# A change to a kernel

A Trainium2 kernel in raw Bass. Each change is traced through the code before it is run; then its result is given, and at the end why.

## The inputs

From the reference program:

~~~python
D_MODEL = 1024
BATCH = 1
SEQ = 1024
DEPTH = 1
CHUNK = 64
N_META = 16
D_MIX = D_MODEL
D_A = D_MIX // 2
HEAD_A = 64
H_A = D_A // HEAD_A
LORA_W = 64
LORA_A = 64
LORA_G = 128
DECAY_SCALE = math.exp(-0.5)
GN_EPS_A = 64e-5
D_B = D_MIX - D_A
H_B = 4
HEAD_B = D_B // H_B
ROPE_BASE = 10000.0
GN_EPS_B = 1e-5
P_A = 3 * D_A + LORA_W + LORA_A + LORA_G
P_B = 4 * D_B
P_IN = P_A + P_B
N_GROUPS = 4
EXPERTS_PER_GROUP = 8
N_EXPERTS = N_GROUPS * EXPERTS_PER_GROUP
TOP_K = 2
D_EXPERT = 512
MOE_BLOCK = 128
NORM_EPS = 1e-6
kernel_name = 'hybrid_rwkv7_retention_hmoe'
_drawn_inputs = setup_inputs
def setup_inputs(seed: int = 0) -> dict:
    key = jax.random.key(seed)
    ks = iter(jax.random.split(key, 32))
    f32 = jnp.float32
    nrm = lambda shape, scale: jax.random.normal(next(ks), shape, f32) * scale
    D = D_MODEL
    return {
        'x': nrm((BATCH, SEQ, D), 1.0),
        'meta_tokens': nrm((N_META, D), 1.0),
        'norm_mix': 1.0 + nrm((DEPTH, D), 0.02),
        'w_in': nrm((DEPTH, D, P_IN), D ** -0.5),
        'shift_mu': jax.random.uniform(next(ks), (DEPTH, P_A), f32, 0.1, 0.9),
        'decay_w0': jax.random.uniform(next(ks), (DEPTH, D_A), f32, -3.0, 3.0),
        'decay_up': nrm((DEPTH, LORA_W, D_A), 0.5 * LORA_W ** -0.5),
        'iclr_a0': nrm((DEPTH, D_A), 0.5),
        'iclr_up': nrm((DEPTH, LORA_A, D_A), 0.5 * LORA_A ** -0.5),
        'gate_up': nrm((DEPTH, LORA_G, D_A), LORA_G ** -0.5),
        'k_k': 0.85 + nrm((DEPTH, D_A), 0.05),
        'k_a': 1.0 + nrm((DEPTH, D_A), 0.05),
        'r_k': nrm((DEPTH, D_A), 0.1),
        'ln_w_a': 1.0 + nrm((DEPTH, D_A), 0.02),
        'ln_b_a': nrm((DEPTH, D_A), 0.02),
        'gn_w_b': 1.0 + nrm((DEPTH, D_B), 0.02),
        'w_out': nrm((DEPTH, D_MIX, D), D_MIX ** -0.5),
        'norm_ffn': 1.0 + nrm((DEPTH, D), 0.02),
        'router_group_w': nrm((DEPTH, D, N_GROUPS), D ** -0.5),
        'router_group_b': nrm((DEPTH, N_GROUPS), 0.01),
        'router_expert_w': nrm((DEPTH, D, N_EXPERTS), D ** -0.5),
        'router_expert_b': nrm((DEPTH, N_EXPERTS), 0.01),
        'moe_w_gate': nrm((DEPTH, N_EXPERTS, D, D_EXPERT), D ** -0.5),
        'moe_w_up': nrm((DEPTH, N_EXPERTS, D, D_EXPERT), D ** -0.5),
        'moe_w_down': nrm((DEPTH, N_EXPERTS, D_EXPERT, D), D_EXPERT ** -0.5),
        'norm_final': 1.0 + nrm((D,), 0.02),
    }
def setup_inputs(seed=0):
    import zlib
    import numpy as np
    out = dict(_drawn_inputs(seed))
    spreads = {}
    factors = {'k_k': 12.132,
     'ln_w_a': 11.381,
     'ln_b_a': 12.337,
     'gn_w_b': 9.553,
     'router_group_b': 19.445,
     'router_expert_b': 21.707,
     'norm_final': 7.85,
     'norm_ffn': 3.857}
    for name, (base, spread) in spreads.items():
        noise = np.random.default_rng([zlib.crc32(name.encode()), seed]).standard_normal(out[name].shape)
        drawn = base * np.exp(spread * noise) if base else spread * noise
        out[name] = __import__('jax').numpy.asarray(drawn.astype(out[name].dtype))
    for name, factor in factors.items():
        out[name] = (out[name] * factor).astype(out[name].dtype)
    return out
~~~

## The kernel

This version passes the check below. Parts that the changes do not touch are left out, as marked.

~~~python
from contextlib import ExitStack
import math
import numpy as np
import concourse.bass as bass
from concourse import mybir
F32, F32R, I32 = mybir.dt.float32, mybir.dt.float32r, mybir.dt.int32
ACT = mybir.ActivationFunctionType
ALU = mybir.AluOpType
X = mybir.AxisListType.X
P = 128
D = 1024
KD = D // P
SEQ = 1024
N_META = 16
NT = SEQ // P + 1
NTX = SEQ // P
TOK = N_META + SEQ
ROWS = NT * P
C = 64
# ... lines 20 to 23 left out
N_GROUPS, PER_GROUP, NE = 4, 8, 32
NR = N_GROUPS + NE
DE = 512
KE = DE // P
DECAY = math.exp(-0.5)
EXTRA = (2 * SEQ - 1) // P
NBLK = NE + EXTRA
# ... lines 31 to 45 left out
    one = lambda at: np.arange(at, at + P)
# ... lines 47 to 117 left out
def fills():
# ... lines 119 to 127 left out
    return {name: i for i, name in enumerate(order)}
FILL = fills()
# ... lines 130 to 135 stand in the diff
        def sem(name):
            if name not in sems:
# ... lines 138 to 144 stand in the diff
            return stack.enter_context(nc.sbuf_tensor(name, shape, dt))
        scr = lambda name, shape, dt=F32: nc.dram_tensor(name, shape, dt, kind="Internal").ap()
# ... lines 147 to 149 left out
        h2_dram = scr("h2_rows", (SEQ, D))
        u2_dram = scr("u2_rows", (SEQ, D))
        y_dram = scr("y_slots", (NBLK * P, D))
        ps = top.enter_context(nc.psum_tensor("ps", [P, 8, 512], F32))
# ... lines 154 to 161 left out
        def two_names(stack, name, shape, dt, other, other_shape, other_dt=F32):
            at = -(-nc.sbuf_base // 32) * 32
            first = tile(stack, name, shape, dt)
            assert nc.sbuf_base == at + 4 * math.prod(shape[1:])
            return first, nc.alloc_sbuf_tensor_at(other, other_shape, other_dt, offset=at)
# ... lines 167 to 169 left out
        slot_row, count = tile(top, "slot_row", [P, NBLK], I32), tile(top, "count", [P, NE])
        route_consts = tile(top, "route_consts", [P, NROUTE])
        def route_cst(name):
            a, b = ROUTE_AT[name]
            return route_consts[:, a:b]
        slots, weight = tile(top, "slots", [P, 2, NTX], I32), tile(top, "weight", [P, 2, NTX])
        extra = tile(top, "extra", [1, 1 + EXTRA], I32)
        gap = -nc.sbuf_base % 512
# ... lines 178 to 184 stand in the diff
ZEROS_FROM = 4
def project(nc, d, env):
    sem, tile, ps, ident, consts, half, cst = (env[k] for k in ("sem", "tile", "ps", "ident", "consts", "half", "cst"))
    two_names, fm_dram, tm_dram, tm_meta_dram, decay = (env[k] for k in ("two_names", "fm_dram", "tm_dram", "tm_meta_dram", "decay"))
    y_dram = env["y_dram"]
    with ExitStack() as s:
# ... lines 191 to 235 left out
        h_in = [tm[:, 0, :]] + [ap[:, 0:D] for ap in (k, tw, ta, cum, e_neg, kk, k2, b)]
# ... lines 237 to 264 left out
        with nc.Block() as block:
# ... lines 266 to 408 left out
                def high(t):
                    w = N_META if t == 0 else P
                    b_ = 3 + 2 * (t % 2)
                    act.wait_ge(sem("u_turned"), t + 1)
                    act.activation(u_hi[:, :, tile_cols(t)].rearrange("p (a k) t -> p a k t", a=2),
                                   ps[:, b_:b_ + 2, 0:4 * w].rearrange("p a (k t) -> p a k t", k=4),
                                   ACT.Copy).then_inc(sem("u_hi_ready"), 1)
# ... lines 416 to 662 left out
                def low(n):
                    dve.wait_ge(sem("w_hi_ready"), n + 1)
                    dve.tensor_tensor(w_lo[n % 3][:], w_raw[n % 3][:], w_hi[n % 3][:].bitcast(F32), ALU.subtract
                                      ).then_inc(sem("w_lo_ready"), 1)
# ... lines 667 to 874 left out
                dve.wait_ge(sem("consts_loaded"), 16)
# ... lines 876 to 954 left out
            def _(pe):
# ... lines 956 to 1093 left out
                pe.wait_ge(sem("consts_loaded"), 16)
# ... lines 1095 to 1129 left out
                            turn_block(("rv", i - 1), rv[(i - 1) % 2])
# ... lines 1131 to 1136 stand in the diff
        env[k] for k in ("fm_dram", "tm_dram", "tm_meta_dram", "h2_dram", "u2_dram", "y_dram", "half", "logits", "decay"))
# ... lines 1138 to 1143 stand in the diff
            if nc.sbuf_base <= first_at < nc.sbuf_base + 4 * math.prod(shape):
                tile(s, "first_features", [P, (first_at - nc.sbuf_base) // 4 + 4 * len(FM_NAMES) * P + 12 * N_META])
            return tile(s, name, [P, *shape], dt)
# ... lines 1147 to 1149 left out
        assert NTX % 2 == 0 and nc.sbuf_base == weights_at + 2 * 4 * KD * DE
        v_even, gate_bonus, r_even = sb("v_even", DA), sb("gate_bonus", 2, DA), sb("r_even", 4, P)
# ... lines 1152 to 1161 stand in the diff
        z0, m_t = sb("z0", 2, DA), sb("m_t", 2, DA // 2)
# ... lines 1163 to 1165 left out
        memory = [sb(f"memory{i}", DB) for i in range(2)]
        stat = sb("mix_stat", 10, HA)
        both, load = [sb(f"both{i}", NE) for i in range(2)], [sb(f"load{i}", NE) for i in range(2)]
        e_log, pick, top = sb("t_log", NE), sb("t_pick", NE), sb("route_top", 4)
        is_slot, in_slot = [sb(f"is_slot{j}", P) for j in range(2)], [sb(f"in_slot{j}", NE) for j in range(2)]
        slot_sum = sb("slot_sum", NE)
        (m_ld_t, m_ld, m_ak_t, m_l2, m_l2_t, m_l4, m_l4_t, m_l8) = (h2[0:N_META, i * P:(i + 1) * P] for i in range(8))
        m_inv, m_q, m_w = u2[0:N_META, 0:P], u2[0:N_META, P:P + DA], h_in[0:N_META, 0:DA]
        def feat(t, name):
            i = FM_NAMES.index(name) * 4
            rows = r_even[:] if name == "r" and t % 2 == 0 else fm1[:, i:i + 4, :]
            return rows.rearrange("p q t -> p (q t)")
        def toks(t, name):
            i = TM_NAMES.index(name) - TM_NAMES.index("gate")
            if i >= 0:
                return gate_bonus[:, i, :]
            return v_even[:] if name == "v" and t % 2 == 0 else tm[:, TM_NAMES.index(name), :]
# ... lines 1183 to 1202 left out
        with nc.Block() as block:
            @block.sync
            def _(sp):
                def load_fm(t, first, last):
                    cols = slice(N_META + (t - 1) * P, N_META + t * P)
# ... lines 1208 to 1210 left out
                def load_tm(t, first, last):
                    a, b = TM_NAMES.index(first), TM_NAMES.index(last) + 1
                    rows = gate_bonus[:].rearrange("p a c -> p (a c)") if first == "gate" else tm[:, a:b, :].rearrange("p a c -> p (a c)")
# ... lines 1214 to 1217 left out
                def store_h2(n):
                    sp.wait_ge(sem("h2_ready"), 2 * n)
                    sp.dma_start(h2_dram[(n - 1) * P:n * P, :], h2[:]).then_inc(sem("h2_stored"), 16)
                def store_u2(n):
                    sp.wait_ge(sem("u2_ready"), n)
                    sp.dma_start(u2_dram[(n - 1) * P:n * P, :], u2[:]).then_inc(sem("u2_stored"), 16)
# ... lines 1224 to 1267 left out
                        sp.dma_start(first_raw[i][:, k, :], d[name][0][:, k, :]).then_inc(sem("first_weights_loaded"), 16)
                        sp.wait_ge(sem("first_weights_loaded"), 16 * (4 * i + q + 1))
# ... lines 1270 to 1290 left out
                    sp.wait_ge(sem("n_m_done"), t)
# ... lines 1292 to 1299 stand in the diff
            @block.gpsimd
            def _(pool):
# ... lines 1302 to 1311 left out
                for k in range(4):
                    pool.wait_ge(sem("w_out_hi_ready"), k + 1)
                    pool.tensor_tensor(w_lo[:, k, :], w_raw[:, k, :], w_hi[:, k, :].bitcast(F32), ALU.subtract).then_inc(sem("w_out_lo_ready_a"), 1)
                for t in range(2, NT):
                    rstd_a(t - 1)
                    rstd_b(t)
# ... lines 1318 to 1323 stand in the diff
                    act.wait_ge(sem(after), count)
                    act.activation(dst, src, ACT.Copy).then_inc(sem(done), 1)
# ... lines 1326 to 1331 left out
                def mean_square(n):
                    act.wait_ge(sem("h2_ready"), 2 * n)
                    if n > 1:
                        act.wait_ge(sem("u2_stored"), 16 * (n - 1))
                    act.activation(u2[:], h2[:], ACT.Square, scale=D ** -0.5, accum_out=stat[:, 7, 2:3]).then_inc(sem("h2_mean_square"), 1)
# ... lines 1337 to 1390 left out
                act.wait_ge(sem("consts_loaded"), 16)
                for t in range(1, NT):
                    body(t)
# ... lines 1394 to 1399 stand in the diff
                    dve.tensor_tensor(dst, a, b, op).then_inc(sem(done), 1)
# ... lines 1401 to 1435 left out
                def a_variance(n):
# ... lines 1437 to 1441 left out
                    dve.tensor_reduce(stat[:, 1, :], heads(y_sq[:]), X, ALU.add).then_inc(sem("a_sum_sq"), 1)
# ... lines 1443 to 1454 stand in the diff
                    tt(a_lo[:].rearrange("p k t -> p (k t)"), ps[:, 7, :], a_hi[:].rearrange("p k t -> p (k t)").bitcast(F32), ALU.subtract, "a_lo_ready")
                def low_b(t, bank):
                    dve.wait_ge(sem("b_hi_ready"), t)
                    tt(b_lo[:].rearrange("p k t -> p (k t)"), ps[:, bank, :], b_hi[:].rearrange("p k t -> p (k t)").bitcast(F32), ALU.subtract, "b_lo_ready")
# ... lines 1459 to 1472 stand in the diff
                def norm(n):
                    dve.wait_ge(sem("h2_ready"), 2 * n)
                    dve.wait_ge(sem("rstd_h"), n)
                    dve.wait_ge(sem("router_loaded"), 16 * 6)
                    dve.scalar_tensor_tensor(u2[:], h2[:], stat[:, 7, 1:2], gain[:], ALU.mult, ALU.mult).then_inc(sem("u2_ready"), 1)
# ... lines 1478 to 1495 left out
                def choose_group(n):
                    dve.wait_ge(sem("logits_ready"), n)
                    group = pick[:, 0:N_GROUPS]
                    first_of_max(group, top[:, 1:2], logits[:, n - 1, 0:N_GROUPS], route_cst("group_prio"), group)
                    step(dve.tensor_scalar(group, group, BIG, -BIG, ALU.mult, ALU.add))
                    step(dve.tensor_tensor(heads(e_log[:], N_GROUPS), heads(logits[:, n - 1, N_GROUPS:NR], N_GROUPS),
                                           group.unsqueeze(2).to_broadcast([P, N_GROUPS, PER_GROUP]), ALU.add))
# ... lines 1503 to 1524 left out
                def rows(n, bank=6):
                    dve.wait_ge(sem("rows_done"), n)
                    step(dve.tensor_tensor(slot_sum[:], slot_sum[:], ps[:, bank, 128:128 + NE], ALU.add))
# ... lines 1528 to 1694 left out
                dve.wait_ge(sem("consts_loaded"), 16)
# ... lines 1696 to 1699 left out
                    body(t)
# ... lines 1701 to 1728 stand in the diff
                def turn4(bank, src):
                    for j in range(4):
                        tr = pe.transpose(ps[:, bank, j * P:(j + 1) * P], src[:, j * P:(j + 1) * P], ident)
                    return tr
# ... lines 1733 to 1813 left out
                def m_state():
                    pe.wait_ge(sem("m_copies_ready"), M_COPIES["w"])
                    for h in range(HA):
                        a, q, f = h % 2, h // 2, slice(h * C, (h + 1) * C)
                        out_ = ps[a * C:(a + 1) * C, 7, q * C:(q + 1) * C]
# ... lines 1819 to 1829 stand in the diff
                    if n == 1:
# ... lines 1831 to 1837 left out
                def turn_y(n):
# ... lines 1839 to 1841 left out
                    turn4(7, y).then_inc(sem("y_turned"), 1)
                def rwkv_rows_0(n):
                    if n == 1:
                        pe.wait_ge(sem("w_out_lo_ready_a"), 4)
# ... lines 1846 to 1872 stand in the diff
                        mm = pe.matmul(ps[:, bank, 128:128 + NE], is_slot[j][:], in_slot[j][:], start=(j == 0), stop=(j == 1))
                    mm.then_inc(sem("rows_done"), 1)
# ... lines 1875 to 2052 left out
                    mm.then_inc(sem("y1_done"), 1)
                pe.wait_ge(sem("consts_loaded"), 16)
# ... lines 2055 to 2071 stand in the diff
    h2_dram, u2_dram, y_dram, half, logits = (env[k] for k in ("h2_dram", "u2_dram", "y_dram", "half", "logits"))
    hot, e_max, r_of, slot_row, count = (env[k] for k in ("hot", "e_max", "r_of", "slot_row", "count"))
    NTR = NT - 1
    with ExitStack() as outer:
        slots, weight, extra, rows_at = (env[k] for k in ("slots", "weight", "extra", "weights_at"))
        assert nc.sbuf_base == rows_at
        first_lo = [tile(outer, f"{n}_lo0", [P, KD, DE], F32R) for n in ("gate", "up")]
        (gate_lo, gate_raw), (up_lo, up_raw) = (
            zip((first_lo[i], env["first_raw"][i]), two_names(outer, f"{n}_lo1", [P, KD, DE], F32R, f"{n}_raw1", [P, KD, DE]))
            for i, n in enumerate(("gate", "up")))
        down_lo, down_raw = zip(*(two_names(outer, f"down_lo{b}", [P, KE, D], F32R, f"down_raw{b}", [P, KE, D]) for b in range(2)))
        wg_v = d["moe_w_gate"]
        wu_v = d["moe_w_up"]
        wd_v = d["moe_w_down"]
        def one(view, e):
            return (view[e:e + 1] if isinstance(e, int) else view[bass.ds(e, 1)]).rearrange("a p k n -> p (a k) n")
        with ExitStack() as s:
            def sb(name, *shape):
                return tile(s, name, [P, *shape])
            h_at = -(-nc.sbuf_base // 32) * 32
            gate_hi, up_hi = tile(s, "gate_hi", [P, KD, DE], F32R), tile(s, "up_hi", [P, KD, DE], F32R)
            down_hi = tile(s, "down_hi", [P, KE, D], F32R)
            assert NTR * D <= 2 * KD * DE and KE * D <= KD * DE
            h_in = nc.alloc_sbuf_tensor_at("h_last", [P, NTR, D], F32, offset=rows_at)
# ... lines 2096 to 2103 stand in the diff
            act_t, hid = sb("act_t", DE), sb("hid", DE)
            y_out = [sb(f"y_out{b}", D) for b in range(2)]
            more_row = tile(s, "more_row", [P, 1], I32)
# ... lines 2107 to 2135 left out
            def is_first(e):
                return isinstance(e, int) and e == 0
# ... lines 2138 to 2148 stand in the diff
                    def gate_up(e, b):
                        sp.wait_ge(sem("gate_done"), e - 1)
                        sp.dma_start(gate_raw[b][:], one(wg_v, e)).then_inc(sem(f"w_gate_loaded{b}"), 16)
                        sp.wait_ge(sem("up_done"), e - 1)
                        sp.dma_start(up_raw[b][:], one(wu_v, e)).then_inc(sem(f"w_up_loaded{b}"), 16)
                    def down(e, b):
                        sp.wait_ge(sem("down_done"), e - 1)
                        sp.dma_start(down_raw[b][:], one(wd_v, e)).then_inc(sem(f"w_down_loaded{b}"), 16)
# ... lines 2157 to 2167 left out
                        sp.wait_ge(sem("up_done"), n + NE - 1)
# ... lines 2169 to 2175 left out
                    sp.wait_ge(sem("up_done"), NE - 1)
# ... lines 2177 to 2180 left out
                    def residual_again():
                        for t in range(NTR):
                            sp.dma_start(h_in[:, t, :], h2_dram[t * P:(t + 1) * P, :]).then_inc(sem("h_again_loaded"), 16)
                    over_extra(sp, more, early_over, residual_again)
                    sp.sem_inc(sem("more_over"), 1)
                    sp.wait_ge(sem("out_stored"), 16 * NTR)
                @block.gpsimd
                def _(pool):
                    def bring_x(e):
                        if e >= 2:
                            pool.wait_ge(sem("x_turned"), e - 1)
                        pool.indirect_dma_start(x_rows[e % 2][:], None, u2_dram, bass.IndirectOffsetOnAxis(ap=slot_row[:, e:e + 1], axis=0)
                                                ).then_inc(sem(f"x_rows_loaded{e % 2}"), 16)
                    def low(name, e):
                        raw, lo, hi, cut = matrices[name]
                        if name == "down" and e == NE - 1:
                            hi = down_hi_last
# ... lines 2198 to 2206 stand in the diff
                        low("up", e)
# ... lines 2208 to 2212 left out
                    def more(n):
                        pool.wait_ge(sem("x_rows_loaded1"), 16 * NE // 2)
# ... lines 2215 to 2249 left out
                def _(act):
                    def high(name, e, b):
                        raw, lo, hi, cut = matrices[name]
                        if not is_first(e):
                            act.wait_ge(sem(f"{name}_done"), e)
                        act.activation(hi[:], raw[b][:], ACT.Copy).then_inc(sem(f"{name}_hi_ready"), 1)
                    def turned_x(e):
                        act.wait_ge(sem("x_turned"), e + 1)
                        act.activation(x_hi[:], ps[:, 4:6, :].rearrange("p a (k t) -> p (a k) t", t=P), ACT.Copy
                                       ).then_inc(sem("x_hi_ready"), 1)
                    def gated(e):
                        act.wait_ge(sem("gate_done"), e + 1)
# ... lines 2262 to 2266 left out
                    def finish(e, b, n):
# ... lines 2268 to 2272 left out
                        act.dma_start(y_dram[bass.ds(e * P, P), :], y_out[b][:]).then_inc(sem(f"y_stored{b}"), 16)
                    def body(e, b, n, first, last):
# ... lines 2275 to 2282 left out
                        if not last:
                            act.wait_ge(sem(f"w_gate_loaded{1 - b}"), 16 * (n + b + 1))
                            high("gate", e + 1, 1 - b)
# ... lines 2286 to 2296 stand in the diff
                    act.activation(e_ratio[:], e_gap[:], ACT.Exp).then_inc(sem("e_ratio_ready"), 1)
                    run_pairs(act, body, NE)
                    act.wait_ge(sem("w_down_loaded1"), 16 * (NE // 2))
                    act.activation(down_hi_last[:], down_raw[1][:], ACT.Copy).then_inc(sem("down_hi_ready"), 1)
# ... lines 2301 to 2303 left out
                    for c in range(2):
                        cols = slice(c * 512, (c + 1) * 512)
                        act.wait_ge(sem("down_done" if c else "last_half_done"), NE if c else 1)
                        act.activation(y_out[1][:, cols], ps[:, c, :], ACT.Copy).then_inc(sem("y_evacuated" if c else "last_half_out"), 1)
                        act.wait_ge(sem("y_evacuated" if c else "last_half_out"), NE if c else 1)
                        act.dma_start(y_dram[(NE - 1) * P:NE * P, cols], y_out[1][:, cols]).then_inc(sem("y_stored1"), 16)
# ... lines 2310 to 2333 left out
                def _(dve):
                    def low(name, e, b, whole=False):
                        raw, lo, hi, cut = matrices[name]
                        cut = None if whole else cut
                        if name == "down" and isinstance(e, int) and e == NE - 1:
                            hi = down_hi_last
                        dve.wait_ge(sem(f"{name}_hi_ready"), e + 1)
                        dve.tensor_tensor(lo[b][:, :cut, :], raw[b][:, :cut, :], hi[:, :cut, :].bitcast(F32),
                                          ALU.subtract).then_inc(sem(f"{name}_lo_ready"), 1)
                    def turned_x(e):
                        dve.wait_ge(sem("x_hi_ready"), e + 1)
                        dve.tensor_tensor(x_lo[:], ps[:, 4:6, :].rearrange("p a (k t) -> p (a k) t", t=P), x_hi[:].bitcast(F32),
                                          ALU.subtract).then_inc(sem("x_lo_ready"), 1)
                    def turned_hid(e):
                        dve.wait_ge(sem("hid_hi_ready"), e + 1)
                        hi, lo = (x_hi[:, 0:KE, :], x_lo[:, 0:KE, :]) if isinstance(e, int) and e == NE - 1 else (hid_hi[:], hid_lo[:])
# ... lines 2350 to 2357 left out
                        dve.wait_ge(sem("up_done"), e + 1)
# ... lines 2359 to 2376 left out
                    def tt(dst, a, b, op):
                        step(dve.tensor_tensor(dst, a, b, op))
# ... lines 2379 to 2400 left out
                        step(dve.tensor_tensor_scan(more_end[:], cst("ones")[:, 0:NE], more_blocks[:], 0.0, ALU.mult, ALU.add))
# ... lines 2402 to 2512 left out
                def _(pe):
                    def turn_x(e, b):
                        if not is_first(e):
                            pe.wait_ge(sem("x_hi_ready"), e)
                            pe.wait_ge(sem("x_lo_ready"), e)
# ... lines 2518 to 2561 stand in the diff
                    def extra_rows():
                        pe.wait_ge(sem("extra_entries_ready"), 1)
                        for i in range(2 * NTR):
# ... lines 2565 to 2581 stand in the diff
                    pe.wait_ge(sem("x_rows_loaded0"), 16)
                    turn_x(0, 0)
                    run_pairs(pe, body, NE)
                    def more(n):
# ... lines 2586 to 2595 stand in the diff
          'router_expert_w', 'router_expert_b', 'moe_w_gate', 'moe_w_up', 'moe_w_down', 'norm_final']
# ... lines 2597 to 2619 left out
    data = {}
    for name, a in arrays.items():
        data[name] = nc.dram_tensor("in_" + name, a.shape, mybir.dt.from_np(a.dtype), kind="ExternalInput").ap()
# ... lines 2623 to 2626 left out
~~~

## The check

Each version is built for the chip and then run in the instruction-level simulator with its race detector on. The run must end, and the outputs must be finite and agree with the reference within bounds. A version can fail by a data race, a semaphore race, a deadlock, NaN or inf, wrong values, a read of memory that it has not written, or a refusal by the build. The simulator fills memory that was never written with NaN and refuses most reads of bytes that still belong to an earlier tile.

## Change 1, to the kernel above

~~~diff
--- before.py
+++ after.py
@@ -130,6 +130,8 @@
 META_TURNS = [(name, q) for q in range(4) for name in ("bh", "kh", "v")]
 META_TURNS += [("kd", p, a) for p in range(2) for a in range(2)] + [("rv", i) for i in range(4)]
 META_NO = {name: i for i, name in enumerate(META_TURNS)}
+KEPT = ("consts_loaded", "x_rows_loaded0", "x_rows_loaded1", "w_gate_loaded1", "w_up_loaded1")
+MATRIX = 4 * KD * DE
 def layer(nc, d, out):
     with ExitStack() as top:
         sems = {}
@@ -138,7 +140,7 @@
                 sems[name] = nc.alloc_semaphore(name=name)
             return sems[name]
         def free_sems():
-            names = [n for n in sems if n != "consts_loaded"]
+            names = [n for n in sems if n not in KEPT]
             nc.clear_and_free_semaphores([sems.pop(n) for n in names])
             nc.all_engine_barrier()
         def tile(stack, name, shape, dt=F32):
@@ -178,7 +180,11 @@
         if gap:
             tile(top, "up_to_the_line", [P, gap // 4])
         weights_at = nc.sbuf_base
-        first_raw = [nc.alloc_sbuf_tensor_at(f"{n}_raw0", [P, KD, DE], F32, offset=weights_at + i * 4 * KD * DE) for i, n in enumerate(("gate", "up"))]
+        first_raw = [nc.alloc_sbuf_tensor_at(f"{n}_raw0", [P, KD, DE], F32, offset=weights_at + i * MATRIX) for i, n in enumerate(("gate", "up"))]
+        second_raw = [nc.alloc_sbuf_tensor_at(f"second_{n}_raw", [P, KD, DE], F32, offset=weights_at + (2 + i) * MATRIX) for i, n in enumerate(("gate", "up"))]
+        first_gate_lo = nc.alloc_sbuf_tensor_at("first_gate_lo", [P, KD, DE], F32R, offset=weights_at)
+        first_gate_hi = nc.alloc_sbuf_tensor_at("first_gate_hi", [P, KD, DE], F32R, offset=weights_at + 6 * MATRIX)
+        first_x = [nc.alloc_sbuf_tensor_at(f"first_x{b}", [P, D], F32, offset=weights_at + 9 * MATRIX + b * 4 * D) for b in range(2)]
         mix(nc, d, locals())
         free_sems()
         dispatch_and_experts(nc, d, out, locals())
@@ -1131,6 +1137,9 @@
                 pe.wait_ge(sem("zr_done"), UNIT_NO[NB - 1, 2] + 1 - N_SH)
                 turn_block(("rv", 3), rv[1])
     return first_at, fm1, m_fm
+LAST_HALF = 1
+COUNT_BANK, ROWS_BANK = 2, 3
+GATE_CUT, DOWN_CUT = 6, 3
 def mix(nc, d, env):
     sem, tile, ps, ident, cst = (env[k] for k in ("sem", "tile", "ps", "ident", "cst"))
     fm_dram, tm_dram, tm_meta_dram, h2_dram, u2_dram, y_dram, half, logits, decay = (
@@ -1138,6 +1147,7 @@
     hot, e_max, r_of, slot_row, count, route_consts, route_cst = (
         env[k] for k in ("hot", "e_max", "r_of", "slot_row", "count", "route_consts", "route_cst"))
     weights_at, first_raw, first_at, fm1, m_fm = (env[k] for k in ("weights_at", "first_raw", "first_at", "fm1", "m_fm"))
+    second_raw, first_gate_lo, first_gate_hi, first_x = (env[k] for k in ("second_raw", "first_gate_lo", "first_gate_hi", "first_x"))
     BIG = 1e30
     with ExitStack() as s:
         def sb(name, *shape, dt=F32):
@@ -1152,10 +1162,11 @@
         w_hi = tile(s, "w_out_hi", [P, KD, D], F32R)
         w_lo, w_raw = env["two_names"](s, "w_out_lo", [P, KD, D], F32R, "w_out_raw", [P, KD, D])
         assert nc.sbuf_base <= first_at
+        a_hi, a_lo, b_hi, b_lo = (sb(n, 4, P, dt=F32R) for n in ("a_hi", "a_lo", "b_hi", "b_lo"))
+        assert nc.sbuf_base == weights_at + 7 * MATRIX
         router_w = sb("router_w", KD, NR)
         gain, router_b, ffn_gain = sb("norm_ffn_rows", D), sb("router_b", NR), sb("ffn_gain", KD)
         h_in, h2, u2, h2_t = sb("h_res", D), sb("h2", D), sb("u2", D), sb("h2_t", KD, P)
-        a_hi, a_lo, b_hi, b_lo = (sb(n, 4, P, dt=F32R) for n in ("a_hi", "a_lo", "b_hi", "b_lo"))
         ld_t, ld, lo, rb_t, rk_t, l2, inv, y = (sb(n, DA) for n in ("ld_t", "ld", "lo", "rb_t", "rk_t", "l2", "inv", "y"))
         l8, rz_t, q_m, x_m, x_t, x2_t, x_p, scratch = l2, l2, ak_t, ld_t, ld, l4_t, lo, sb("scratch", DA)
         y_sq = ret_sq = crossed = memory_d = scratch
@@ -1292,8 +1303,10 @@
                 sp.wait_ge(sem("mixed_b_ready"), NTX)
                 first_weights(0, "moe_w_gate")
                 first_weights(1, "moe_w_up")
-                store_h2(NTX)
-                store_u2(NTX)
+                sp.wait_ge(sem("proj1_done"), NTX)
+                sp.wait_ge(sem("proj0_done"), NTX)
+                sp.dma_start(second_raw[0][:], d["moe_w_gate"][1]).then_inc(sem("w_gate_loaded1"), 16)
+                sp.dma_start(second_raw[1][:], d["moe_w_up"][1]).then_inc(sem("w_up_loaded1"), 16)
                 sp.wait_ge(sem("h2_stored"), 16 * NTX)
                 sp.wait_ge(sem("u2_stored"), 16 * NTX)
                 sp.wait_ge(sem("route_consts_loaded"), 16)
@@ -1318,6 +1331,15 @@
                     rstd_h(t - 1)
                 rstd_a(NTX)
                 rstd_h(NTX)
+                pool.wait_ge(sem("first_gate_hi_ready"), 1)
+                pool.tensor_tensor(first_gate_lo[:, GATE_CUT:, :], first_raw[0][:, GATE_CUT:, :], first_gate_hi[:, GATE_CUT:, :].bitcast(F32),
+                                   ALU.subtract).then_inc(sem("first_gate_lo2_ready"), 1)
+                pool.wait_ge(sem("u2_stored"), 16 * NTX)
+                pool.wait_ge(sem("slot_row_ready"), 1)
+                for b in range(2):
+                    pool.indirect_dma_start(first_x[b][:], None, u2_dram, bass.IndirectOffsetOnAxis(ap=slot_row[:, b:b + 1], axis=0)
+                                            ).then_inc(sem(f"x_rows_loaded{b}"), 16)
+                pool.wait_ge(sem("first_gate_lo2_ready"), 1)
             @block.scalar
             def _(act):
                 def copy(dst, src, after, count, done):
@@ -1394,6 +1416,14 @@
                 mixed_rows_a(NTX)
                 h2_rows(NTX)
                 mean_square(NTX)
+                act.dma_start(h2_dram[(NTX - 1) * P:NTX * P, :], h2[:]).then_inc(sem("h2_stored"), 16)
+                act.wait_ge(sem("first_weights_loaded"), 16 * 4)
+                act.wait_ge(sem("proj1_done"), NTX)
+                act.activation(first_gate_hi[:, GATE_CUT:, :], first_raw[0][:, GATE_CUT:, :], ACT.Copy).then_inc(sem("first_gate_hi_ready"), 1)
+                act.activation(first_gate_hi[:, 0:GATE_CUT, :], first_raw[0][:, 0:GATE_CUT, :], ACT.Copy).then_inc(sem("first_gate_hi_ready"), 1)
+                act.wait_ge(sem("u2_ready"), NTX)
+                act.dma_start(u2_dram[(NTX - 1) * P:NTX * P, :], u2[:]).then_inc(sem("u2_stored"), 16)
+                act.wait_ge(sem("first_gate_hi_ready"), 2)
             @block.vector
             def _(dve):
                 def tt(dst, a, b, op, done):
@@ -1443,12 +1473,12 @@
                     dve.wait_ge(sem("a_sum_sq"), n)
                     dve.tensor_scalar(stat[:, 1, :], stat[:, 1, :], 1.0 / HEAD_A, 64e-5, ALU.mult, ALU.add).then_inc(sem("var_a"), 1)
                 def a_gate(n):
+                    dve.wait_ge(sem("tm_gate_loaded"), 16 * n)
+                    tt(y[:], y[:], toks(n, "gate"), ALU.mult, "a_gated")
                     dve.wait_ge(sem("rstd_a"), n)
+                    dve.wait_ge(sem("a_gated"), n)
                     tt(heads(y[:]), heads(y[:]), per_head(stat[:, 2, :]), ALU.mult, "a_normed")
                     dve.wait_ge(sem("a_normed"), n)
-                    dve.wait_ge(sem("tm_gate_loaded"), 16 * n)
-                    tt(y[:], y[:], toks(n, "gate"), ALU.mult, "a_gated")
-                    dve.wait_ge(sem("a_gated"), n)
                     tt(y[:], y[:], toks(n, "bonus"), ALU.add, "mixed_a_ready")
                 def low_a(n):
                     dve.wait_ge(sem("a_hi_ready"), n)
@@ -1459,14 +1489,14 @@
                 def w_low(k):
                     dve.wait_ge(sem("w_out_hi_ready"), k + 1)
                     tt(w_lo[:, k, :], w_raw[:, k, :], w_hi[:, k, :].bitcast(F32), ALU.subtract, "w_out_lo_ready_b")
-                def residual(n, c):
+                def residual(n, c, bank=None):
                     cols = slice(c * 512, (c + 1) * 512)
                     if c == 0:
                         dve.wait_ge(sem("h_res_loaded"), 16 * n)
                         if n > 1:
                             dve.wait_ge(sem("h2_stored"), 16 * (n - 1))
                     dve.wait_ge(sem(f"proj{c}_done"), n)
-                    tt(h2[:, cols], h_in[:, cols], ps[:, 6 + c, :], ALU.add, "h2_ready")
+                    tt(h2[:, cols], h_in[:, cols], ps[:, 6 + c if bank is None else bank, :], ALU.add, "h2_ready")
                 def h_variance(n):
                     dve.wait_ge(sem("h2_mean_square"), n)
                     dve.tensor_scalar(stat[:, 7, 0:1], stat[:, 7, 2:3], 1e-6, None, ALU.add).then_inc(sem("var_h"), 1)
@@ -1701,28 +1731,28 @@
                 a_mean(NTX)
                 a_centre(NTX)
                 a_variance(NTX)
-                choose_group(NTX - 1)
                 a_gate(NTX)
                 low_a(NTX)
+                choose_group(NTX - 1)
                 choose_first(NTX - 1)
                 choose_second(NTX - 1)
                 residual(NTX, 0)
-                rows(NTX - 2, 0)
+                residual(NTX, 1, LAST_HALF)
+                rows(NTX - 2, ROWS_BANK)
                 ranks(NTX - 1, 0)
                 entries(NTX - 1)
-                rows(NTX - 1, 0)
-                residual(NTX, 1)
                 h_variance(NTX)
-                norm(NTX)
                 logits_of(NTX)
                 choose_group(NTX)
                 choose_first(NTX)
                 choose_second(NTX)
+                norm(NTX)
+                rows(NTX - 1, ROWS_BANK)
                 ranks(NTX, 0)
                 entries(NTX)
-                rows(NTX, 0)
-                dve.tensor_copy(slot_row[:, 0:NE], slot_sum[:]).then_inc(sem("slot_row_ready"), 1)
-                dve.tensor_copy(count[:], ps[:, 0, 192:192 + NE]).then_inc(sem("slot_row_ready"), 1)
+                dve.wait_ge(sem("rows_done"), NTX)
+                dve.tensor_tensor(slot_row[:, 0:NE], slot_sum[:], ps[:, ROWS_BANK, 128:128 + NE], ALU.add).then_inc(sem("slot_row_ready"), 1)
+                dve.tensor_copy(count[:], ps[:, COUNT_BANK, 192:192 + NE]).then_inc(sem("slot_row_ready"), 1)
                 dve.wait_ge(sem("slot_row_ready"), 2)
             @block.tensor
             def _(pe):
@@ -1819,11 +1849,11 @@
                         pe.matmul(out_, m_toks("bh")[:, f], m_w[:, f], start=True, stop=False)
                         mm = pe.matmul(out_, m_toks("kh")[:, f], m_toks("v")[:, f], start=False, stop=True)
                     mm.then_inc(sem("m_products_done"), 1)
-                def project(c, hi, lo, at_, first, last):
+                def project(c, hi, lo, at_, first, last, bank=None):
                     cols = slice(c * 512, (c + 1) * 512)
                     for k_ in range(4):
                         for i, (rows, w) in enumerate(((hi, w_hi), (lo, w_hi), (hi, w_lo))):
-                            mm = pe.matmul(ps[:, 6 + c, :], rows[:, k_, :], w[:, at_ + k_, cols],
+                            mm = pe.matmul(ps[:, 6 + c if bank is None else bank, :], rows[:, k_, :], w[:, at_ + k_, cols],
                                            start=(first and k_ == 0 and i == 0), stop=(last and k_ == 3 and i == 2))
                     return mm
                 def ret_rows_0(n):
@@ -1846,27 +1876,33 @@
                     pe.wait_ge(sem("a_hi_ready"), n)
                     pe.wait_ge(sem("a_lo_ready"), n)
                     project(0, a_hi, a_lo, 0, False, True).then_inc(sem("proj0_done"), 1)
-                def ret_rows_1(n):
-                    project(1, b_hi, b_lo, 4, True, False)
-                def rwkv_rows_1(n):
-                    project(1, a_hi, a_lo, 0, False, True).then_inc(sem("proj1_done"), 1)
+                def ret_rows_1(n, bank=None):
+                    project(1, b_hi, b_lo, 4, True, False, bank)
+                def rwkv_rows_1(n, bank=None):
+                    project(1, a_hi, a_lo, 0, False, True, bank).then_inc(sem("proj1_done"), 1)
+                def turn_h2_0(n):
+                    pe.wait_ge(sem("h2_ready"), 2 * n - 1)
+                    turn4(6, h2[:, 0:512]).then_inc(sem("h2_turned0"), 1)
+                def turn_h2_1(n):
+                    pe.wait_ge(sem("h2_ready"), 2 * n)
+                    turn4(7, h2[:, 512:D]).then_inc(sem("h2_turned1"), 1)
                 def turn_h2(n):
-                    pe.wait_ge(sem("h2_ready"), 2 * n)
-                    turn4(6, h2[:, 0:512]).then_inc(sem("h2_turned0"), 1)
-                    turn4(7, h2[:, 512:D]).then_inc(sem("h2_turned1"), 1)
+                    turn_h2_0(n)
+                    turn_h2_1(n)
                 def route(n):
                     pe.wait_ge(sem("router_scaled"), 1)
                     pe.wait_ge(sem("h2_t0_ready"), n)
-                    pe.wait_ge(sem("h2_t1_ready"), n)
                     for k_ in range(KD):
+                        if k_ == 4:
+                            pe.wait_ge(sem("h2_t1_ready"), n)
                         mm = pe.matmul(ps[:, 6, 0:NR], h2_t[:, k_, :], router_w[:, k_, :], start=(k_ == 0), stop=(k_ == KD - 1))
                     mm.then_inc(sem("router_done"), 1)
                 def rank(n, bank=6):
                     pe.wait_ge(sem("chosen"), n)
-                    if n == NTX:
-                        pe.matmul(ps[:, bank, 192:192 + NE], route_cst("ones"), load[n % 2][:], start=True, stop=True)
                     pe.matmul(ps[:, bank, 64:64 + NE], route_cst("before"), both[n % 2][:], start=True, stop=False)
                     pe.matmul(ps[:, bank, 64:64 + NE], route_cst("ones"), load[(n - 1) % 2][:], start=False, stop=True).then_inc(sem("rank_done"), 1)
+                    if n == NTX:
+                        pe.matmul(ps[:, COUNT_BANK, 192:192 + NE], route_cst("ones"), load[n % 2][:], start=True, stop=True)
                 def rows_of(n, bank=6):
                     pe.wait_ge(sem("entries_ready"), 4 * n)
                     for j in range(2):
@@ -2055,17 +2091,18 @@
                 for t in range(1, NT):
                     body(t)
                 ret_rows_0(NTX)
+                ret_rows_1(NTX, LAST_HALF)
                 turn_y(NTX)
                 rwkv_rows_0(NTX)
+                rwkv_rows_1(NTX, LAST_HALF)
+                turn_h2_0(NTX)
+                rows_of(NTX - 2, ROWS_BANK)
                 rank(NTX - 1, 0)
-                rows_of(NTX - 2, 0)
-                ret_rows_1(NTX)
-                rows_of(NTX - 1, 0)
-                rwkv_rows_1(NTX)
-                turn_h2(NTX)
+                turn_h2_1(NTX)
                 route(NTX)
+                rows_of(NTX - 1, ROWS_BANK)
                 rank(NTX, 0)
-                rows_of(NTX, 0)
+                rows_of(NTX, ROWS_BANK)
 def dispatch_and_experts(nc, d, out, env):
     sem, tile, ps, ident = (env[k] for k in ("sem", "tile", "ps", "ident"))
     two_names, cst = env["two_names"], env["route_cst"]
@@ -2096,8 +2133,9 @@
             y_lower = nc.alloc_sbuf_tensor_at("y_lower", [P, NTR, D], F32, offset=rows_at + 8 * KD * DE)
             y_upper = nc.alloc_sbuf_tensor_at("y_upper", [P, NTR, D], F32, offset=h_at + 4 * KD * DE)
             down_hi_last = nc.alloc_sbuf_tensor_at("down_hi_last", [P, KE, D], F32R, offset=h_at)
-            matrices = {"gate": (gate_raw, gate_lo, gate_hi, 6), "up": (up_raw, up_lo, up_hi, 6),
-                        "down": (down_raw, down_lo, down_hi, 3)}
+            matrices = {"gate": (gate_raw, gate_lo, gate_hi, GATE_CUT), "up": (up_raw, up_lo, up_hi, GATE_CUT),
+                        "down": (down_raw, down_lo, down_hi, DOWN_CUT)}
+            assert h_at == rows_at + 6 * MATRIX and nc.sbuf_base == rows_at + 9 * MATRIX
             x_rows = [sb(f"x_rows{b}", D) for b in range(2)]
             x_hi, x_lo = (tile(s, n, [P, KD, P], F32R) for n in ("x_hi", "x_lo"))
             hid_hi, hid_lo = (tile(s, n, [P, KE, P], F32R) for n in ("hid_hi", "hid_lo"))
@@ -2138,11 +2176,10 @@
             with nc.Block() as block:
                 @block.sync
                 def _(sp):
-                    sp.sem_inc(sem("w_gate_loaded0"), 16)
                     sp.sem_inc(sem("w_up_loaded0"), 16)
+                    sp.sem_inc(sem("gate_hi_ready"), 1)
+                    sp.sem_inc(sem("gate_lo2_ready"), 1)
                     sp.wait_ge(sem("x_rows_loaded0"), 16)
-                    sp.dma_start(gate_raw[1][:], one(wg_v, 1)).then_inc(sem("w_gate_loaded1"), 16)
-                    sp.dma_start(up_raw[1][:], one(wu_v, 1)).then_inc(sem("w_up_loaded1"), 16)
                     for b in range(2):
                         sp.dma_start(down_raw[b][:], one(wd_v, b)).then_inc(sem(f"w_down_loaded{b}"), 16)
                     sp.dma_start(gain[:], d["norm_final"].partition_broadcast(P)).then_inc(sem("last_gain_loaded"), 16)
@@ -2198,9 +2235,6 @@
                         pool.wait_ge(sem(f"{name}_hi_ready"), e + 1)
                         pool.tensor_tensor(lo[e % 2][:, cut:, :], raw[e % 2][:, cut:, :], hi[:, cut:, :].bitcast(F32),
                                            ALU.subtract).then_inc(sem(f"{name}_lo2_ready"), 1)
-                    bring_x(0)
-                    bring_x(1)
-                    low("gate", 0)
                     for e in range(NE):
                         if e + 2 < NE:
                             bring_x(e + 2)
@@ -2286,11 +2320,9 @@
                             turned_x(e + 1)
                             act.wait_ge(sem(f"w_up_loaded{1 - b}"), 16 * (n + b + 1))
                             high("up", e + 1, 1 - b)
-                    act.wait_ge(sem("w_gate_loaded0"), 16)
-                    high("gate", 0, 0)
-                    turned_x(0)
                     act.wait_ge(sem("w_up_loaded0"), 16)
                     high("up", 0, 0)
+                    turned_x(0)
                     act.wait_ge(sem("g_exp_in"), 1)
                     act.activation(g_exp[:], g_exp[:], ACT.Exp).then_inc(sem("g_exp_ready"), 1)
                     act.wait_ge(sem("e_gap_ready"), 1)
@@ -2518,44 +2550,50 @@
                         for k in range(KD):
                             mm = pe.transpose(ps[:, 4 + k // 4, (k % 4) * P:(k % 4 + 1) * P], x_rows[b][:, k * P:(k + 1) * P], ident)
                         mm.then_inc(sem("x_turned"), 1)
-                    def product(bank, a_hi, a_lo, hi, lo, ks, cols=slice(None)):
+                    def product(bank, a_hi, a_lo, hi, lo, ks, cols=slice(None), rest=None):
                         for k in range(ks):
+                            if rest and k == rest[0]:
+                                rest[1]()
                             for i, (a, w) in enumerate(((a_hi, hi), (a_hi, lo), (a_lo, hi))):
                                 mm = pe.matmul(ps[:, bank, :], a[:, k, :], w[:, k, cols],
                                                start=(k == 0 and i == 0), stop=(k == ks - 1 and i == 2))
                         return mm
-                    def gate(e, b):
+                    def gate(e, b, whole=False):
                         pe.wait_ge(sem("x_hi_ready"), e + 1)
                         pe.wait_ge(sem("x_lo_ready"), e + 1)
                         pe.wait_ge(sem("gate_hi_ready"), e + 1)
                         pe.wait_ge(sem("gate_lo_ready"), e + 1)
                         if not is_first(e):
                             pe.wait_ge(sem("hid_half"), e)
-                        product(0, x_hi, x_lo, gate_hi, gate_lo[b], KD).then_inc(sem("gate_done"), 1)
-                    def up(e, b):
+                        rest = None if whole else (GATE_CUT, lambda: pe.wait_ge(sem("gate_lo2_ready"), e + 1))
+                        product(0, x_hi, x_lo, gate_hi, gate_lo[b], KD, rest=rest).then_inc(sem("gate_done"), 1)
+                    def up(e, b, whole=False):
                         pe.wait_ge(sem("up_hi_ready"), e + 1)
                         pe.wait_ge(sem("up_lo_ready"), e + 1)
                         if not is_first(e):
                             pe.wait_ge(sem("hid_ready"), e)
-                        product(1, x_hi, x_lo, up_hi, up_lo[b], KD).then_inc(sem("up_done"), 1)
+                        rest = None if whole else (GATE_CUT, lambda: pe.wait_ge(sem("up_lo2_ready"), e + 1))
+                        product(1, x_hi, x_lo, up_hi, up_lo[b], KD, rest=rest).then_inc(sem("up_done"), 1)
                     def turn_hid(e):
                         pe.wait_ge(sem("hid_ready"), e + 1)
                         for k in range(KE):
                             mm = pe.transpose(ps[:, 2, k * P:(k + 1) * P], hid[:, k * P:(k + 1) * P], ident)
                         mm.then_inc(sem("hid_turned"), 1)
                     def last_down(e, b):
-                        for name in ("hid_hi", "hid_lo", "down_hi", "down_lo", "down_lo2"):
+                        for name in ("hid_hi", "hid_lo", "down_hi", "down_lo"):
                             pe.wait_ge(sem(f"{name}_ready"), e + 1)
-                        product(0, x_hi, x_lo, down_hi_last, down_lo[b], KE, slice(0, 512)).then_inc(sem("last_half_done"), 1)
+                        rest = (DOWN_CUT, lambda: pe.wait_ge(sem("down_lo2_ready"), e + 1))
+                        product(0, x_hi, x_lo, down_hi_last, down_lo[b], KE, slice(0, 512), rest).then_inc(sem("last_half_done"), 1)
                         product(1, x_hi, x_lo, down_hi_last, down_lo[b], KE, slice(512, D)).then_inc(sem("down_done"), 1)
-                    def down(e, b, between=None):
+                    def down(e, b, between=None, whole=False):
                         pe.wait_ge(sem("hid_hi_ready"), e + 1)
                         pe.wait_ge(sem("hid_lo_ready"), e + 1)
                         pe.wait_ge(sem("down_hi_ready"), e + 1)
                         pe.wait_ge(sem("down_lo_ready"), e + 1)
                         if not is_first(e):
                             pe.wait_ge(sem("y_evacuated"), e)
-                        product(6, hid_hi, hid_lo, down_hi, down_lo[b], KE, slice(0, 512))
+                        rest = None if whole else (DOWN_CUT, lambda: pe.wait_ge(sem("down_lo2_ready"), e + 1))
+                        product(6, hid_hi, hid_lo, down_hi, down_lo[b], KE, slice(0, 512), rest)
                         if between:
                             between()
                         product(7, hid_hi, hid_lo, down_hi, down_lo[b], KE, slice(512, D)).then_inc(sem("down_done"), 1)
@@ -2565,17 +2603,14 @@
                             mm = pe.matmul(ps[:, 3, 0:EXTRA], is_slot[:, i, :], in_extra[:, i, :], start=(i == 0), stop=(i == 2 * NTR - 1))
                         mm.then_inc(sem("extra_rows_done"), 1)
                     def body(e, b, n, first, last):
-                        pe.wait_ge(sem("gate_lo2_ready"), e + 1)
                         gate(e, b)
                         if not first:
                             turn_hid(e - 1)
-                        pe.wait_ge(sem("up_lo2_ready"), e + 1)
                         up(e, b)
                         if not last:
                             pe.wait_ge(sem(f"x_rows_loaded{1 - b}"), 16 * (n + 1 + b))
                             turn_x(e + 1, 1 - b)
                         if not first:
-                            pe.wait_ge(sem("down_lo2_ready"), e)
                             down(e - 1, 1 - b, (lambda: turn_hid(e)) if last else None)
                         if last:
                             last_down(e, b)
@@ -2586,10 +2621,10 @@
                         e = n + (NE - 1)
                         pe.wait_ge(sem("more_x_loaded"), n * 16)
                         turn_x(e, 0)
-                        gate(e, 0)
-                        up(e, 0)
+                        gate(e, 0, whole=True)
+                        up(e, 0, whole=True)
                         turn_hid(e)
-                        down(e, 0)
+                        down(e, 0, whole=True)
                     over_extra(pe, more, extra_rows)
 _NAMES = ['x', 'meta_tokens', 'norm_mix', 'w_in', 'shift_mu', 'decay_w0', 'decay_up', 'iclr_a0', 'iclr_up', 'gate_up',
           'k_k', 'k_a', 'r_k', 'ln_w_a', 'ln_b_a', 'gn_w_b', 'w_out', 'norm_ffn', 'router_group_w', 'router_group_b',
~~~

### Trace

1. Hunks in order.
   - Constants: `KEPT` (five semaphores survive `free_sems`) and `MATRIX` = 4·8·512 = 16384 bytes.
   - Layer: new names `second_raw` (+2M, +3M), `first_gate_lo` (+0), `first_gate_hi` (+6M), `first_x` (+9M).
   - Mix setup: `a_hi..b_lo` move before `router_w`; bank constants 1, 2 and 3 appear.
   - Mix sync: last h2/u2 stores leave; loads of expert 1 gate/up arrive, incrementing `w_gate_loaded1` and `w_up_loaded1`.
   - Mix pool: tail of gate low part, two gathers on `x_rows_loaded0/1`.
   - Mix scalar: last h2/u2 stores, `first_gate_hi`.
   - Mix vector: `a_gate` multiplies by the gate first; `residual` takes a bank; tail reordered; `slot_row` formed in one add.
   - Mix tensor: bank arguments, split `turn_h2`, reordered tail.
   - Experts: cuts named; sync drops `sem_inc(w_gate_loaded0, 16)` and the two loads, adds increments of `gate_hi_ready` and `gate_lo2_ready`; pool drops `bring_x(0)`, `bring_x(1)`, `low("gate", 0)`; scalar drops the wait on `w_gate_loaded0` and `high("gate", 0, 0)`; tensor moves the `lo2` waits inside `product`.

2. Layout. After the base assert at +2M come `v_even` 2 KiB, `gate_bonus` 4, `r_even` 2, `w_hi` 32, `w_lo` 32, and the four hi/lo tiles 8: 80 KiB = 5M, so the new assert at +7M agrees. In the experts, `gate_lo0`, `up_lo0` take 2M, `gate_raw1` and `up_raw1` start at +2M and +3M, `down` at +4M and +5M, `gate_hi` at +6M, `x_rows` at +9M. Each new name matches the address its later name has.

3. Does the expert 1 load overwrite live bytes? `second_raw` covers `v_even`, `gate_bonus`, `r_even` and `w_hi` k 0 to 5. The sync queue waits `proj1_done` and `proj0_done` at 8. The last projection needs `a_hi`, which needs `mixed_a_ready`, whose add reads the bonus. The projections are the last readers of `w_hi`. Those two waits cover it.

4. Does `first_gate_hi` land on live data? It spans the last 8 KiB of `w_lo` and the four hi/lo tiles. Scalar waits `proj1_done >= NTX`, and on the tensor queue `rwkv_rows_0(NTX)` precedes `rwkv_rows_1(NTX, LAST_HALF)`; matmuls complete in program order. Ordered.

5. `first_x` lies 32 KiB past +7M. Summing `router_w` 1152, `gain` 4096, router biases about 200, four D rows 16384, then 2 KiB tiles puts it over `l2`, `inv`, `y`, `scratch` and a little of `z0`. The gather waits `slot_row_ready`, late on the vector queue, after the norms; `y` was turned before `a_hi`. Some readers of `z0` are in left-out lines; nothing printed reads it late.

6. Last stores. `act.dma_start(h2_dram...)` follows `mean_square`, which waits `h2_ready` 16. The u2 store waits `u2_ready` 8. `norm` waits `rstd_h`, which depends on `mean_square` through `h2_mean_square`, so u2 as square scratch is finished. The gathers wait `u2_stored` 128. Ordered, and the DMA completion count is the full one.

7. PSUM. `turn_h2_0` writes bank 6 after `h2_ready` 15, the add that read bank 6. `route` overwrites bank 6 after `h2_t0_ready`, the copy out. The second half accumulates in bank 1 and its residual reads bank 1, matching arguments. The count goes to bank 2 before `rows_of(NTX)`, so `rows_done` covers it. The earlier users of banks 1 to 3 are in left-out lines.

8. `a_gate`: y·gate·rstd + bonus equals y·rstd·gate + bonus. The wait on `a_sum_sq` in `a_variance` precedes the write of y. Values hold.

9. Expert starting counts. `gate_hi_ready` gets 1 from sync, standing for the hi part made in mix. Scalar's own first increment, `high("gate", 1, 1)`, waits `gate_done` 1, hence after `gate(0)` has passed its wait for 1. `gate_lo2_ready` likewise replaces pool's first. `x_rows_loaded0` and `1` enter at 16 because they are in `KEPT`, and pool's `bring_x(2)` makes the former 32.

10. `w_gate_loaded1` enters at 16. Scalar at e=0, b=0, n=0 waits `16 * (n + b + 1)` = 16: met.

11. Now `w_gate_loaded0`, which is not in `KEPT`. Its starting `sem_inc` of 16 is gone. The question is whether the waits counted that 16. At e=1, b=1, n=0 scalar runs `act.wait_ge(sem(f"w_gate_loaded{1 - b}"), 16 * (n + b + 1))` = 32 before `high("gate", 2, 0)`. The loads: `gate_up(2, 0)` waits `gate_done >= 1` and adds 16. Total 16, not 32. Before the change the sum was 16 + 16 = 32, exact.

12. Is n perhaps numbered otherwise? The tensor wait `x_rows_loaded{1 - b}` at `16 * (n + 1 + b)` has the same form; at e=0 it needs the single gather of row set 1, giving n=0, and at e=1 it needs gathers 0 and 2, giving 32. `w_up_loaded0` keeps its 16 start and then uses the same formula. So n=0 for the first pair and the expected count is 32.

13. Could a later load supply the missing 16? The next on slot 0 is `gate_up(4, 0)`, held by `sp.wait_ge(sem("gate_done"), e - 1)` = 3. `gate_done` 3 needs `gate(2, 0)`, which waits `gate_hi_ready >= 3`. That count is 1 from sync, 1 from `high("gate", 1)`, and the third only from `high("gate", 2)`, which sits behind the wait for 32. Scalar, tensor and sync wait on one another. The left-out sync lines are unchanged; if one added another 16, the old wait for 32 would have been met before the load landed. The loop closes on every schedule.

14. The other suspicions are at most possible faults in unseen lines on banks 1 to 3 or `z0`. The certain one is the lost starting count of `w_gate_loaded0`: the experts should stop at the second expert, scalar waiting for 32 with the semaphore at 16. Forecast: a hang.

Verdict before the run: it deadlocks (chance of passing: 4 in 100).

### Result

The version read memory that it had not written, or went out of bounds.

~~~text
RuntimeError: Attempt to read data for sbuf tensor gate_hi (id: 140) accessed memory that's potentially conflicting with
  - first_gate_hi_4700 (line 186, 
~~~

## Trying a fix

The message, cut after `(line 186, `, says that a read through `gate_hi` (id 140) met bytes belonging to `first_gate_hi_4700`; line 186 is the new `first_gate_hi` allocation. The mixing block writes the high part there, at `weights_at + 6 * MATRIX`. The experts then read it as the separate tensor `gate_hi`, likely first in vector's `low("gate", 0)`. Equal addresses do not hand over ownership. A repair must read through the tensor that wrote, as `gate_raw[0]` already does with `first_raw[0]`. Rebinding the expert names keeps both the new early work and the reserved space. The same slip covers `first_gate_lo`, both `second_raw` tensors and both `first_x` tensors. Steps 11 to 13 hold as well: the missing 16 on `w_gate_loaded0` would stop the second expert, so its starting increment returns.

~~~diff
--- before.py
+++ after.py
@@ -2117,4 +2117,6 @@
             zip((first_lo[i], env["first_raw"][i]), two_names(outer, f"{n}_lo1", [P, KD, DE], F32R, f"{n}_raw1", [P, KD, DE]))
             for i, n in enumerate(("gate", "up")))
+        gate_lo = (env["first_gate_lo"], gate_lo[1])
+        gate_raw, up_raw = zip(env["first_raw"], env["second_raw"])
         down_lo, down_raw = zip(*(two_names(outer, f"down_lo{b}", [P, KE, D], F32R, f"down_raw{b}", [P, KE, D]) for b in range(2)))
         wg_v = d["moe_w_gate"]
@@ -2128,4 +2130,5 @@
             h_at = -(-nc.sbuf_base // 32) * 32
             gate_hi, up_hi = tile(s, "gate_hi", [P, KD, DE], F32R), tile(s, "up_hi", [P, KD, DE], F32R)
+            gate_hi = env["first_gate_hi"]
             down_hi = tile(s, "down_hi", [P, KE, D], F32R)
             assert NTR * D <= 2 * KD * DE and KE * D <= KD * DE
@@ -2138,4 +2141,5 @@
             assert h_at == rows_at + 6 * MATRIX and nc.sbuf_base == rows_at + 9 * MATRIX
             x_rows = [sb(f"x_rows{b}", D) for b in range(2)]
+            x_rows = env["first_x"]
             x_hi, x_lo = (tile(s, n, [P, KD, P], F32R) for n in ("x_hi", "x_lo"))
             hid_hi, hid_lo = (tile(s, n, [P, KE, P], F32R) for n in ("hid_hi", "hid_lo"))
@@ -2177,4 +2181,5 @@
                 @block.sync
                 def _(sp):
+                    sp.sem_inc(sem("w_gate_loaded0"), 16)
                     sp.sem_inc(sem("w_up_loaded0"), 16)
                     sp.sem_inc(sem("gate_hi_ready"), 1)
~~~

Every buffer filled before the experts is now read through the tensor that filled it. The old tiles still reserve their space, so the asserts at 6 and 9 `MATRIX` hold and no total changes. `w_gate_loaded0` reaches 32 once expert 2 has landed, as before the change. The remaining risks are a left-out line that holds an old tensor, and a fault in the experts' unseen lines that the early stop hid. Both look smaller than the chance of a pass. Chance of passing: 82 in 100.

The patched version passed the check.

The pass confirms the four hunks together and none of them alone; the patched version was not run on a chip. The rebindings only quiet the check: each new name has its old tile's address, so the same bytes are read. The added `sp.sem_inc(sem("w_gate_loaded0"), 16)` does alter the program and restores the count that expert 2 needs. No early load, conversion or gather is given up, and no order is added beyond the kernel's own.

## Why change 1 failed

The rule that decides is in the check's text: most reads of bytes that still belong to an earlier tile are refused. Before the change scalar's `high("gate", 0, 0)` wrote expert 0's high part under the name that the experts read. The change deletes that write and puts `sp.sem_inc(sem("gate_hi_ready"), 1)` in its place, which passes the wait but moves no ownership.

Only the checker objects to this read: scalar waits `first_gate_hi_ready` at 2 before the mixing block ends, so the bytes are complete.

The trace in hindsight. Step 2 is right about the layout, but its closing line, "Each new name matches the address its later name has", was taken to be enough; the trace never asks whether a read through the later name is allowed. Step 9 then let sync's increment stand "for the hi part made in mix" without asking under which name that part was written.

Step 14 is wrong in leaving only possible faults in unseen lines beside the lost count, and in taking that count as the first stop. That wait for 32 guards `high("gate", 2, 0)`, while expert 0 reads `gate_hi` before it, so the refusal precedes any hang.

The second fault holds on recount, with scalar, tensor and sync in a cycle. The recount rests on n being 0 for the first pair, which step 12 infers from the waits because the body of `run_pairs` is left out. No run shows it, since the failing run stopped earlier and the patched version already has the count. On a chip that count would be missing too, so the failing version would hang there (not run).

To carry over. When a write moves into an earlier phase under a new fixed-address tensor, check that the later phase reads those bytes through that same tensor unless it first writes them anew, because this checker follows ownership as well as address. When an early load or conversion is removed, recount every later threshold on its semaphore.
